# A change to a kernel

A Trainium2 kernel in raw Bass. Each change is traced through the code before it is run; then its result is given, and at the end why.

## The inputs

From the reference program:

~~~python
D_MODEL = 1024
BATCH = 1
SEQ = 4096
DEPTH = 1
DEC_BATCH = 1
DEC_SEQ = 64
PAST_LEN = 4096
CHUNK = 64
RET_HEADS = 4
RET_DK = D_MODEL // 8
RET_DV = D_MODEL // 8
RET_WIDTH = RET_HEADS * RET_DV
ATT_HEAD_DIM = 64
ATT_Q_HEADS = (D_MODEL // 2) // ATT_HEAD_DIM
ATT_KV_HEADS = 2
ATT_GROUP = ATT_Q_HEADS // ATT_KV_HEADS
ATT_WIDTH = ATT_Q_HEADS * ATT_HEAD_DIM
WINDOW = 128
MIX_WIDTH = RET_WIDTH + ATT_WIDTH
IN_WIDTH = (2 * RET_HEADS * RET_DK + RET_HEADS * RET_DV + RET_WIDTH
            + ATT_WIDTH + 2 * ATT_KV_HEADS * ATT_HEAD_DIM + ATT_WIDTH)
ROPE_BASE = 10000.0
NORM_EPS = 1e-6
GN_EPS = 1e-5
kernel_name = "hymba_retention_swa_sink_stream_step"
_drawn_inputs = setup_inputs
def setup_inputs(seed: int = 0) -> dict:
    key = jax.random.key(seed)
    ks = jax.random.split(key, 16)
    f = jnp.float32
    D = D_MODEL
    x_prompt = jax.random.normal(ks[0], (BATCH, SEQ, D), f)
    x_sample = jax.random.normal(ks[1], (DEC_BATCH, DEC_SEQ, D), f)
    c_prompt = jax.random.normal(ks[2], (BATCH, D), f)
    c_sample = jax.random.normal(ks[3], (DEC_BATCH, D), f)
    state_ret = 0.5 * jax.random.normal(ks[4], (DEPTH, DEC_BATCH, RET_HEADS, RET_DK, RET_DV), f)
    cache_k = jax.random.normal(ks[5], (DEPTH, DEC_BATCH, WINDOW, ATT_KV_HEADS, ATT_HEAD_DIM), f)
    cache_v = jax.random.normal(ks[6], (DEPTH, DEC_BATCH, WINDOW, ATT_KV_HEADS, ATT_HEAD_DIM), f)
    norm_g = 1.0 + 0.02 * jax.random.normal(ks[7], (DEPTH, D), f)
    w_ada = 0.5 * jax.random.normal(ks[8], (DEPTH, D, 3 * D), f) * D ** -0.5
    b_ada = 0.01 * jax.random.normal(ks[9], (DEPTH, 3 * D), f)
    w_in = jax.random.normal(ks[10], (DEPTH, D, IN_WIDTH), f) * D ** -0.5
    sink = 0.5 * jax.random.normal(ks[11], (DEPTH, ATT_Q_HEADS), f)
    w_out = jax.random.normal(ks[12], (DEPTH, MIX_WIDTH, D), f) * MIX_WIDTH ** -0.5
    final_g = 1.0 + 0.02 * jax.random.normal(ks[13], (D,), f)
    return {"x_prompt": x_prompt, "x_sample": x_sample, "c_prompt": c_prompt, "c_sample": c_sample,
            "state_ret": state_ret, "cache_k": cache_k, "cache_v": cache_v,
            "norm_g": norm_g, "w_ada": w_ada, "b_ada": b_ada, "w_in": w_in, "sink": sink,
            "w_out": w_out, "final_g": final_g}
def setup_inputs(seed=0):
    import zlib
    import numpy as np
    out = dict(_drawn_inputs(seed))
    spreads = {}
    factors = {'sink': 38.765, 'final_g': 7.524}
    for name, (base, spread) in spreads.items():
        noise = np.random.default_rng([zlib.crc32(name.encode()), seed]).standard_normal(out[name].shape)
        drawn = base * np.exp(spread * noise) if base else spread * noise
        out[name] = __import__('jax').numpy.asarray(drawn.astype(out[name].dtype))
    for name, factor in factors.items():
        out[name] = (out[name] * factor).astype(out[name].dtype)
    return out
~~~

## The kernel

This version passes the check below. Parts that the changes do not touch are left out, as marked.

~~~python
import itertools
from contextlib import ExitStack
import concourse.bass as bass
from concourse import mybir
F32 = mybir.dt.float32
F32R = mybir.dt.float32r
ALU = mybir.AluOpType
ACT = mybir.ActivationFunctionType
P = 128
D = 1024
KC = D // P
SEQ = 4096
NT = SEQ // P
SAMPLE = NT
HALF = P // 2
COLS = 512
RH = 4
DK = 128
HD = 64
QH = 8
IN_W = 3328
OFF_RQ, OFF_RK, OFF_RV, OFF_RG, OFF_AQ, OFF_KV, OFF_AG = 0, 512, 1024, 1536, 2048, 2560, 2816
KV = 256
NORM_EPS = 1e-6
GN_EPS = 1e-5
GAMMA = [1.0 - 2.0 ** (-5 - h) for h in range(RH)]
SCORE_SCALE = HD ** -0.5
MASKED = -1e30
def build_program(nc, x_prompt, x_sample, c_prompt, c_sample, state_ret, cache_k, cache_v, norm_g, w_ada,
# ... lines 30 to 34 left out
    with ctx:
        def sb(name, shape, dt=F32, where=ctx):
            return where.enter_context(nc.sbuf_tensor(name, shape, dt))
        def sem(name):
            return ctx.enter_context(nc.semaphore(name))
        wh = sb("wh", [P, 4, KC, COLS], F32R)
        wl = sb("wl", [P, 4, KC, COLS], F32R)
# ... lines 42 to 55 left out
        zero = small[:, 25:26]
# ... lines 57 to 97 left out
        squares = sb("squares", [P, D])
        aqk_row = sb("aqk_row", [P, 4, 160])
        aqk_f = sb("aqk_f", [P, 4, 5, 32])
        aq_h = sb("aq_h", [P, 4, P], F32R)
        aq_l = sb("aq_l", [P, 4, P], F32R)
        ak_h = sb("ak_h", [P, 3, P], F32R)
        ak_l = sb("ak_l", [P, 3, P], F32R)
        v_rows = [sb(f"v_row{u}", [P, P]) for u in range(2)]
        v_prev = sb("v_prev", [P, P])
        a_gates = [sb(f"a_gate{u}", [P, COLS]) for u in range(2)]
# ... lines 108 to 118 left out
        old_keys_t = old_k[:, 1]
# ... lines 120 to 132 left out
        bank = [ctx.enter_context(nc.psum_tensor(f"bank{i}", [P, COLS], F32)) for i in range(8)]
# ... lines 134 to 136 left out
        qv_b, kg_b, out0_b, out1_b = bank[0:4]
        s_banks = bank[4:8]
# ... lines 139 to 162 left out
        xb_loaded = [sem(f"xb{u}_loaded") for u in range(2)]
        y_stored = [sem(f"y{u}_stored") for u in range(2)]
        b_set, b_split, bh_hi, zb_ready = (sem(n) for n in ("b_set", "b_split", "bh_hi", "zb_ready"))
        kv_done, aq_done, qk_turned, qk_hi, qk_lo, v_shifted, old_turned = (
            sem(n) for n in ("kv_done", "aq_done", "qk_turned", "qk_hi", "qk_lo", "v_shifted", "old_turned"))
        aqk_stored, aqk_loaded, g_stored, g_loaded = (
            sem(n) for n in ("aqk_stored", "aqk_loaded", "g_stored", "g_loaded"))
        p_stored = [sem(f"p{half}_stored") for half in range(2)]
        p_loaded = [sem(f"p{half}_loaded") for half in range(2)]
        sb_ready, max_done, bias_done, sarg_done, exp_done, pt_done, pv_ready = (
            sem(n) for n in ("sb_ready", "max_done", "bias_done", "sarg_done", "exp_done", "pt_done", "pv_ready"))
        ag_tanh, ag_done, den_done, rden_done, gate_scaled, gate_turned, ya_done, ya_hi, ya_lo = (
            sem(n) for n in ("ag_tanh", "ag_done", "den_done", "rden_done", "gate_scaled", "gate_turned", "ya_done",
                             "ya_hi", "ya_lo"))
        yr_turned, first_masked = sem("yr_turned"), sem("first_masked")
        q_stored, q_loaded, q_turned = sem("q_stored"), sem("q_loaded"), sem("q_turned")
        k_stored, k_loaded = sem("k_stored"), sem("k_loaded")
        xn_stored, xp_loaded, x_turned = sem("xn_stored"), sem("xp_loaded"), sem("x_turned")
        yr_hi, yr_split, o0_ready, o1_ready, o0_read, o1_read, x0_added, x1_added = (
            sem(n) for n in ("yr_hi", "yr_split", "o0_ready", "o1_ready", "o0_read", "o1_read", "x0_added", "x1_added"))
# ... lines 183 to 185 left out
        def wait(eng, s, value):
            if not (isinstance(value, int) and value <= 0):
                eng.wait_ge(s, value)
# ... lines 189 to 202 left out
        N_EARLY = len(pieces)
# ... lines 204 to 248 left out
        def split_hi(act, n):
            arrived(act, n)
            free_of_phase_a(act, n)
            nc.scalar.activation(part_of(n, False), stage_view(n), ACT.Copy).then_inc(w_hi_done, 1)
# ... lines 253 to 256 left out
        FIRST_W, FIRST_GATE = KC, KC + 8
        B_KV, B_Q, B_GATE, B_OUT, B_OUT_LATE = N_EARLY, N_EARLY + 1, N_EARLY + 3, N_EARLY + 5, N_EARLY + 7
        def phase_tiles(eng, slot, last, lead=1):
            for t in range(2 * lead):
                slot(t // 2, t % 2)
            with eng.Fori(lead, NT // 2 - 1) as i:
                slot(i, 0)
                slot(i, 1)
            for t in range(NT - 2, last + 1):
                slot(t // 2, t % 2)
# ... lines 267 to 273 left out
            return (yh, yl) if static(i) and t == 1 else (hh0, hl0)
        def y_of(i, t):
            return (hh0, hl0) if static(i) and t == SAMPLE else (yh, yl)
        def key_slots(ak, u):
            return ak[:, 0:3:2, :] if u else ak[:, 1:2, :]
        def window(ak, rows, u, c):
            first = P * u + HALF * c
            return ak[rows, :, :].rearrange("p s r -> p (s r)")[:, first:first + 3 * HALF]
        def pair_of(aq, half):
            return aq[:, 2 * half:2 * half + 2, :].rearrange("p c (t l r) -> p (c t) l r", t=2, l=2)
        def quarter(cols, b):
            return cols[32 * b:32 * (b + 1)]
        def queries_f(half):
            return aqk_f[:, :, 2 * half:2 * half + 2, :]
        def weighed(i, t, c):
            second = kg_b if static(i) and (t == 0 or t >= NT - 1) else out0_b
            return (second if c else qv_b)[:, 0:KV]
        def v_of(i, u):
            return old_keys_t if static(i) and i == 0 and u == 0 else v_rows[u]
        def ag_bank(i, t):
            return (out0_b, out1_b)[t] if static(i) and t <= 1 else kg_b
        def static(i):
            return isinstance(i, int)
# ... lines 297 to 510 left out
        def _(pool):
# ... lines 512 to 518 left out
            def prep(i, u):
                t = 2 * i + u
                wait(pool, ssq_done, t + 1)
                nc.gpsimd.tensor_tensor(meansq, ssq[:, 0:1], norm_eps, ALU.add).then_inc(rstd_mean, 1)
                wait(pool, rstd_mean, t + 1)
                wait(pool, xn_done, t)
                nc.gpsimd.tensor_tensor(rstd, meansq, neg_half[:, 0:1], ALU.pow).then_inc(rstd_done, 1)
            def slot(i, u):
# ... lines 527 to 529 left out
                if not static(i) or t >= 1:
# ... lines 531 to 533 left out
                    wait(pool, gn_var_done, t)
                    nc.gpsimd.tensor_tensor(gn_rstd, gn_var, neg_half[:, 0:4], ALU.pow).then_inc(gn_rstd_done, 1)
                if static(i) and t == NT - 2:
                    pool.wait_ge(xn_done, NT)
                    nc.gpsimd.memset(xt0[0:HALF, :], 0.0).then_inc(b_set, 1)
            pool.wait_ge(const_set, 2)
            prep(0, 0)
            phase_tiles(pool, slot, SAMPLE + 1, lead=3)
            pool.wait_ge(out_ready, SAMPLE + 1)
            for ak in (ak_h, ak_l):
                nc.gpsimd.tensor_tensor(ak[:, 0, :], zero.to_broadcast([P, P]), zero.to_broadcast([P, P]), ALU.add)
            nc.gpsimd.memset(v_prev[:, :], 0.0).then_inc(b_set, 1)
            def slot_b(i, u):
                t = 2 * i + u
                if not static(i) or t >= 3:
                    wait(pool, fsq_done, t - 2)
                    wait(pool, fin_done, t - 3)
                    nc.gpsimd.tensor_tensor(meansq, ssq[:, 0:1], ssq[:, 1:2], ALU.add).then_inc(fsum_done, 1)
                    wait(pool, fsum_done, t - 2)
                    nc.gpsimd.tensor_tensor(meansq, meansq, norm_eps, ALU.add).then_inc(fmean_done, 1)
                    wait(pool, fmean_done, t - 2)
                    nc.gpsimd.tensor_tensor(rstd, meansq, neg_half[:, 0:1], ALU.pow).then_inc(frstd_done, 1)
                if static(i) and t == SAMPLE + 1:
                    pool.wait_ge(y_stored[0], 16 * (NT // 2))
                    nc.gpsimd.memset(xt0[0:HALF, :], 0.0).then_inc(b_set, 1)
                if not static(i) or 1 <= t < SAMPLE:
                    wait(pool, pv_ready, t)
                    nc.gpsimd.tensor_tensor(v_prev[:, :], (old_keys_t if static(i) and t == 1 else v_rows[1 - u])[:, :], zero.to_broadcast([P, P]),
                                            ALU.add).then_inc(v_shifted, 1)
            phase_tiles(pool, slot_b, SAMPLE + 3, lead=2)
        @block.scalar
        def _(act):
# ... lines 566 to 594 left out
            def split_hb(i, u):
                t = 2 * i + u
                wait(act, hb_loaded, 16 * (t + 1))
                if static(i) and t == 0:
                    act.wait_ge(za_ready, 4 * (SAMPLE + 1))
                if static(i) and t == 1:
                    act.wait_ge(out_ready, SAMPLE + 1)
                else:
                    wait(act, zb_ready, 3 if static(i) and t == 2 else 3 * t)
                nc.scalar.activation(h_of(i, t)[0][:, :, :], hf[:, :, :], ACT.Copy).then_inc(bh_hi, 1)
# ... lines 605 to 648 left out
            def softmax(i, u, half):
                t = 2 * i + u
                n = 2 * t + half + 1
                wait(act, bias_done, n)
                wait(act, pt_done, n - 2)
                p_out = p_in[:, half].rearrange("p b (g k c) -> p b g k c", g=2, k=3)
                for g in range(2):
                    scores_g = s_banks[2 * half + g]
                    for c in range(2):
                        m = 4 * half + 2 * g + c
                        whole, part = 2 * c * P, P + c * HALF
                        nc.scalar.activation(p_out[:, :, g, 2 * c, :],
                                             scores_g[:, whole:whole + P].rearrange("p (b c) -> p b c", b=4), ACT.Exp,
                                             bias=s_bias[:, m:m + 1], scale=SCORE_SCALE, accum_out=sums[:, m, 0:1])
                        nc.scalar.activation(p_out[:, 2 * c:2 * c + 2, g, 1, :],
                                             scores_g[:, part:part + HALF].rearrange("p (b c) -> p b c", b=2), ACT.Exp,
                                             bias=s_bias[:, m:m + 1], scale=SCORE_SCALE, accum_out=sums[:, m, 1:2])
                wait(act, sarg_done, n)
                nc.scalar.activation(sums[:, 4 * half:4 * half + 4, 2], sink_arg[:, 4 * half:4 * half + 4],
                                     ACT.Exp).then_inc(exp_done, 1)
            def kv_rows_out(i, u):
                t = 2 * i + u
                wait(act, zb_ready, 3 * t + 1)
                wait(act, qk_turned, t)
                if not (static(i) and t == 2):
                    wait(act, v_shifted, t - 1)
                rows = slice(HALF if static(i) and t == SAMPLE else 0, P)
                nc.scalar.activation(key_rows(rows), kg_b[rows, 0:P].rearrange("p (b c) -> p b c", b=4), ACT.Copy)
                nc.scalar.activation(v_of(i, u)[rows, :], kg_b[rows, P:2 * P], ACT.Copy).then_inc(kv_done, 1)
            def aq_rows_out(i, u):
                t = 2 * i + u
                wait(act, zb_ready, 3 * t + 2)
                for g in range(2):
                    last = nc.scalar.activation(aqk_row[:, 2 * g:2 * g + 2, 0:P].rearrange("p e (j c) -> p e j c", j=4),
                                                by_blocks(qv_b[:, g * KV:(g + 1) * KV]), ACT.Copy)
                last.then_inc(aq_done, 1)
            def gate_tanh(i, u):
                t = 2 * i + u
                wait(act, zb_ready, 3 * t + 3)
                wait(act, gate_turned, t - 1)
                for g in range(2):
                    cols = slice(g * KV, (g + 1) * KV)
                    last = nc.scalar.activation(blocked(a_gates[u][:, cols]), by_blocks(ag_bank(i, t)[:, cols]), ACT.Tanh, scale=0.5)
                last.then_inc(ag_tanh, 1)
            def gated_hi(i, t):
                wait(act, ya_done, t - 1)
                if static(i) and t == 2:
                    act.wait_ge(zb_ready, 3 * 2)
                wait(act, o1_ready, t - 2)
                nc.scalar.activation(y_of(i, t - 2)[0][:, 4:8, :].rearrange("p j (i r) -> p j i r", i=4),
                                     g_t[:, :, :, :].rearrange("p i j r -> p j i r"), ACT.Copy).then_inc(ya_hi, 1)
            def queries_hi(i, u):
                t = 2 * i + u
                wait(act, qk_turned, t + 1)
                wait(act, sb_ready, 2 * t)
                for half in range(2):
                    nc.scalar.activation(pair_of(aq_h, half), queries_f(half), ACT.Copy)
                if static(i) and t == SAMPLE:
                    act.wait_ge(old_turned, 1)
                    nc.scalar.activation(ak_h[:, 0, :], old_keys_t, ACT.Copy)
                nc.scalar.activation(key_slots(ak_h, u).rearrange("p s (i r) -> p s i r", i=4),
                                     aqk_f[:, :, 4, :].unsqueeze(1).to_broadcast([P, 1 + u, 4, 32]),
                                     ACT.Copy).then_inc(qk_hi, 1)
            def first_tiles():
                split_hb(1, 0)
                kv_rows_out(0, 1)
                aq_rows_out(0, 1)
                gate_tanh(0, 1)
                softmax(0, 0, 0)
                softmax(0, 0, 1)
                queries_hi(0, 1)
                kv_rows_out(1, 0)
                aq_rows_out(1, 0)
                softmax(0, 1, 0)
                softmax(0, 1, 1)
                gated_hi(1, 2)
                gate_tanh(1, 0)
                split_hb(1, 1)
                queries_hi(1, 0)
            def slot_b(i, u):
                t = 2 * i + u
                front = not static(i) or t <= SAMPLE
                mid = not static(i) or 1 <= t <= SAMPLE + 1
                back = not static(i) or 2 <= t <= SAMPLE + 2
                prev = (i + (u - 1) // 2, (u + 1) % 2)
                if static(i) and t in (1, 2):
                    if t == 1:
                        first_tiles()
                    return
                ending = static(i) and t == SAMPLE + 1
                def squares_of_row():
                    xr = xts[1 - u]
                    wait(act, x0_added, t - 2)
                    wait(act, fsum_done, t - 3)
                    nc.scalar.activation(squares[:, 0:COLS], xr[:, 0:COLS], ACT.Square, scale=D ** -0.5, accum_out=ssq[:, 0:1]).then_inc(fsq0_done, 1)
                    wait(act, x1_added, t - 2)
                    wait(act, fsq0_done, t - 2)
                    nc.scalar.activation(squares[:, COLS:D], xr[:, COLS:D], ACT.Square, scale=D ** -0.5, accum_out=ssq[:, 1:2]).then_inc(fsq_done, 1)
                if ending:
                    softmax(*prev, 0)
                    softmax(*prev, 1)
                elif not static(i) or t >= 3:
                    squares_of_row()
                if back:
                    gated_hi(i, t)
                if ending:
                    squares_of_row()
                elif mid:
                    softmax(*prev, 0)
                if front:
                    kv_rows_out(i, u)
                if mid and not ending:
                    softmax(*prev, 1)
                if front:
                    aq_rows_out(i, u)
                    if static(i) and t == 0:
                        split_hb(0, 1)
                    gate_tanh(i, u)
                if not static(i) or 2 <= t + 1 <= SAMPLE:
                    split_hb(i + (u + 1) // 2, (u + 1) % 2)
                if static(i) and t == 0:
                    for n in range(B_OUT_LATE, len(pieces)):
                        split_hi(act, n)
                if front:
                    queries_hi(i, u)
            phase_tiles(act, slot_b, SAMPLE + 3, lead=2)
        @block.vector
        def _(dve):
            V = nc.vector
# ... lines 778 to 780 left out
            tT = c_th.rearrange("p c k -> p k c")
            V.scalar_tensor_tensor(c_silu, tT, 1.0, cT, ALU.add, ALU.mult).then_inc(c_ready, 1)
            dve.wait_ge(c_ready, 1)
            V.tensor_scalar(c_wide[:, :, 0:2], c_silu, 0.5, None, ALU.mult)
# ... lines 785 to 800 left out
            def split_hb(i, u):
                t = 2 * i + u
                wait(dve, bh_hi, t + 1)
                V.tensor_tensor(h_of(i, t)[1][:, :, :], hf[:, :, :], h_of(i, t)[0][:, :, :].bitcast(F32),
                                ALU.subtract).then_inc(b_split, 1)
# ... lines 806 to 984 left out
            def turn_p(i, u, half):
                t = 2 * i + u
                wait(dve, p_loaded[half], 16 * (t + 1))
                wait(dve, pv_ready, t)
                V.transpose(s_row[:, half].rearrange("p b n -> p (b n)"),
                            p_in[:, half].rearrange("p b n -> p (b n)")).then_inc(pt_done, 1)
            def split_yr(i, u):
# ... lines 992 to 1009 left out
                else:
                    wait(dve, o1_ready, t)
                V.tensor_copy(y_hi[:, 0:4, :], turned[:, :, :]).then_inc(yr_hi, 1)
                wait(dve, yr_hi, t + 1)
                V.tensor_tensor(y_lo[:, 0:4, :], turned[:, :, :], y_hi[:, 0:4, :].bitcast(F32), ALU.subtract).then_inc(yr_split, 1)
            ya = g_t[:, :, :, :].rearrange("p i j r -> p j i r")
            def gated(i, t):
                wait(dve, pv_ready, t - 1)
                wait(dve, gate_turned, t - 1)
                for c in range(2):
                    ya_c = g_t[:, 2 * c:2 * c + 2, :, :].rearrange("p t (h l) r -> p h t (l r)", h=2)
                    last = V.tensor_tensor(ya_c, weighed(i, t - 2, c).rearrange("p (h t n) -> p h t n", h=2, t=2), ya_c, ALU.mult)
                last.then_inc(ya_done, 1)
            def gated_lo(i, t):
                wait(dve, ya_hi, t - 1)
                wait(dve, o1_ready, t - 2)
                y_hi, y_lo = y_of(i, t - 2)
                V.tensor_tensor(y_lo[:, 4:8, :].rearrange("p j (i r) -> p j i r", i=4), ya,
                                y_hi[:, 4:8, :].rearrange("p j (i r) -> p j i r", i=4).bitcast(F32),
                                ALU.subtract).then_inc(ya_lo, 1)
            def scale_gate(t, u):
                wait(dve, exp_done, 2 * t)
                wait(dve, gate_scaled, t - 1)
                V.tensor_reduce(den, sums, mybir.AxisListType.X, ALU.add).then_inc(den_done, 1)
                wait(dve, den_done, t)
                for c, b, l in itertools.product(range(2), repeat=3):
                    last = V.reciprocal(quarter(rden, 2 * c + b).rearrange("p (h l g) -> p h l g", h=2, l=2)[:, :, l, :],
                                        quarter(den, 2 * b + l).rearrange("p (h g c) -> p h g c", h=2, g=2)[:, :, :, c])
                last.then_inc(rden_done, 1)
                wait(dve, rden_done, t)
                wait(dve, ag_done, t)
                for b in range(4):
                    ag = heads(a_gates[1 - u][:, b * P:(b + 1) * P], 4)
                    r = rden.rearrange("p (j g) -> p g j", g=2)[:, b // 2, :].unsqueeze(2).to_broadcast([P, 4, 32])
                    last = V.scalar_tensor_tensor(ag, ag, 0.5, r, ALU.mult, ALU.mult)
                last.then_inc(gate_scaled, 1)
            def gate_of(i, u):
                t = 2 * i + u
                wait(dve, ag_tanh, t + 1)
                for b in range(4):
                    ag = heads(a_gates[u][:, b * P:(b + 1) * P], 4)
                    z = by_blocks(ag_bank(i, t)[:, (b // 2) * KV:(b // 2 + 1) * KV])[:, b % 2]
                    last = V.scalar_tensor_tensor(ag, ag, 1.0, z, ALU.add, ALU.mult)
                last.then_inc(ag_done, 1)
            def turn_queries(t):
                wait(dve, aqk_loaded, 16 * (t + 1))
                wait(dve, qk_hi, t)
                wait(dve, qk_lo, t)
                V.transpose(aqk_f[:, :, :, :].rearrange("p i j r -> p (i j r)"),
                            aqk_row[:, :, :].rearrange("p b n -> p (b n)")).then_inc(qk_turned, 1)
            def queries_lo(i, u):
                t = 2 * i + u
                wait(dve, qk_hi, t + 1)
                for half in range(2):
                    V.tensor_tensor(pair_of(aq_l, half), queries_f(half), pair_of(aq_h, half).bitcast(F32), ALU.subtract)
                if static(i) and t == SAMPLE:
                    dve.wait_ge(old_turned, 1)
                    V.tensor_tensor(ak_l[:, 0, :], old_keys_t, ak_h[:, 0, :].bitcast(F32), ALU.subtract)
                V.tensor_tensor(key_slots(ak_l, u).rearrange("p s (i r) -> p s i r", i=4),
                                aqk_f[:, :, 4, :].unsqueeze(1).to_broadcast([P, 1 + u, 4, 32]),
                                key_slots(ak_h, u).rearrange("p s (i r) -> p s i r", i=4).bitcast(F32),
                                ALU.subtract).then_inc(qk_lo, 1)
            def turn_gate(t, u):
                wait(dve, g_loaded, 16 * t)
                wait(dve, ya_lo, t - 1)
                wait(dve, ya_hi, t - 1)
                V.transpose(g_t[:, :, :, :].rearrange("p i j r -> p (i j r)"), a_gates[1 - u][:, :]).then_inc(gate_turned, 1)
# ... lines 1077 to 1094 left out
            def first_tiles():
                dve.wait_ge(fixed_loaded, 16)
                for b in range(4):
                    last = V.tensor_scalar(quarter(neg_sink, b).rearrange("p (h g c) -> p h g c", h=2, g=2),
                                           quarter(sinks, b).rearrange("p (g h l) -> p h g l", g=2, h=2)
                                           [:, :, :, b % 2:b % 2 + 1].to_broadcast([32, 2, 2, 2]), -1.0, None, ALU.mult)
                last.then_inc(const_set, 1)
                dve.wait_ge(const_set, 3)
                split_hb(1, 0)
                gate_of(0, 1)
                row_max(0, 0, 0)
                row_max(0, 0, 1)
                split_yr(0, 0)
                turn_queries(1)
                scale_gate(1, 1)
                queries_lo(0, 1)
                turn_p(0, 0, 0)
                row_max(0, 1, 0)
                turn_p(0, 0, 1)
                row_max(0, 1, 1)
                turn_gate(1, 1)
                gated(1, 2)
                gated_lo(1, 2)
                turn_queries(2)
                scale_gate(2, 0)
                gate_of(1, 0)
                split_hb(1, 1)
                queries_lo(1, 0)
                dve.wait_ge(out_tab_loaded, 32)
                first_out(1, 0)
                second_out(1, 0)
                turn_p(0, 1, 0)
                turn_p(0, 1, 1)
                turn_gate(2, 0)
            def slot_b(i, u):
# ... lines 1130 to 1168 left out
                if static(i) and t == NT - 1:
                    dve.wait_ge(cache_loaded, 8 * 16)
                    V.transpose(old_keys_t, old_keys).then_inc(old_turned, 1)
                if front:
                    turn_queries(t)
                    queries_lo(i, u)
                if back:
                    if static(i) and t == SAMPLE + 2:
                        dve.wait_ge(out_tab_loaded, 48)
# ... lines 1178 to 1187 left out
        def _(pe):
            mm = nc.tensor.matmul
            def dense(out, xh, xl, weights, part=(0, 1, 2), chunks=range(KC), first=True, last=True):
                w_hi, w_lo = weights
                passes = [(xh, w_hi), (xh, w_lo), (xl, w_hi)]
                for n in part:
                    a, b = passes[n]
                    for k in chunks:
                        ins = mm(out, a[:, k, :], b[:, k, :], start=first and n == part[0] and k == chunks[0],
                                 stop=last and n == part[-1] and k == chunks[-1])
                return ins
            def group(g):
                return wh[:, g], wl[:, g]
            def transpose_x(t):
                pe.wait_ge(xn_done, t + 1)
                for k in range(KC):
                    last = nc.tensor.transpose(x_banks[t][k // 4][:, (k % 4) * P:(k % 4 + 1) * P],
                                               xn[:, k * P:(k + 1) * P], ident[:, :])
                last.then_inc(x_transposed, 1)
# ... lines 1207 to 1339 left out
            def scores(i, u):
                t = 2 * i + u
                if static(i) and t == 0:
                    pe.wait_ge(b_set, 2)
                wait(pe, qk_hi, t + 1)
                wait(pe, qk_lo, t + 1)
                for half in range(2):
                    wait(pe, exp_done, 2 * (t - 1) + half + 1)
                    for c in range(2):
                        for n, (q, k) in enumerate(((aq_h, ak_h), (aq_h, ak_l), (aq_l, ak_h))):
                            for g in range(2):
                                rows = slice(g * HD, (g + 1) * HD)
                                last = mm(s_banks[2 * half + g][:, c * 3 * HALF:(c + 1) * 3 * HALF],
                                          q[rows, 2 * half + c, :],
                                          window(k, rows, u, c), start=n == 0, stop=n == 2, tile_position=(g * HD, 0))
                    last.then_inc(sb_ready, 1)
            def weigh(i, u):
                t = 2 * i + u
                if static(i) and t == SAMPLE:
                    pe.wait_ge(older_v_loaded, 32)
                    pe.wait_ge(newer_loaded, 32)
                else:
                    wait(pe, v_shifted, t)
                wait(pe, kv_done, t + 1)
                wait(pe, ag_done, SAMPLE + 1 if static(i) and t == NT - 1 else t + 1)
                wait(pe, o0_read, t)
                wait(pe, pt_done, 2 * t + 2)
                newer = v_of(i, u)
                p_t = s_row[:, :, :, :].rearrange("p h i (g k r) -> p (h i) g k r", g=2, k=3)
                for c in range(2):
                    v = newer if c else v_prev
                    for g in range(2):
                        cols = slice(g * HD, (g + 1) * HD)
                        mm(weighed(i, t, c)[cols, :], v[:, cols], p_t[:, :, g, 2 * c, :], start=True, stop=False,
                           tile_position=(0, g * HD))
                for g in range(2):
                    cols = slice(g * HD, (g + 1) * HD)
                    for c in range(2):
                        rows = slice(c * HALF, (c + 1) * HALF)
                        v = v_prev if c else newer
                        last = mm(weighed(i, t, c)[cols, :], v[rows, cols], p_t[rows, :, g, 1, :], start=False, stop=True,
                                  tile_position=(c * HALF, g * HD))
                last.then_inc(pv_ready, 1)
            def first_tiles():
                dense_kv(0, 1)
                pe.wait_ge(aq_done, 1)
                dense(qv_b[:, :], *h_of(0, 1), group(0)).then_inc(zb_ready, 1)
                dense(ag_bank(0, 1)[:, :], *h_of(0, 1), group(1)).then_inc(zb_ready, 1)
                scores(0, 0)
                dense_kv(1, 0)
                pe.wait_ge(aq_done, 2)
                dense(qv_b[:, :], *h_of(1, 2), group(0)).then_inc(zb_ready, 1)
                y = y_of(1, 0)
                pe.wait_ge(w_lo_done, len(split_pieces))
                pe.wait_ge(yr_split, 1)
                pe.wait_ge(ag_done, 2)
                dense(out0_b[:, :], *y, group(2), chunks=range(4), last=False)
                scores(0, 1)
                dense(out1_b[:, :], *y, group(3), chunks=range(4), last=False)
                pe.wait_ge(aq_done, 3)
                pe.wait_ge(kv_done, 3)
                weigh(0, 0)
                pe.wait_ge(ya_done, 1)
                dense(kg_b[:, :], *h_of(1, 2), group(1)).then_inc(zb_ready, 1)
                pe.wait_ge(ya_hi, 1)
                pe.wait_ge(ya_lo, 1)
                dense(out0_b[:, :], *y, group(2), chunks=range(4, 8), first=False).then_inc(o0_ready, 1)
                dense(out1_b[:, :], *y, group(3), chunks=range(4, 8), first=False).then_inc(o1_ready, 1)
                dense_kv(1, 1)
                weigh(0, 1)
            def slot_b(i, u):
                t = 2 * i + u
                front = not static(i) or 1 <= t <= SAMPLE
                mid = not static(i) or 1 <= t <= SAMPLE + 1
                back = not static(i) or 2 <= t <= SAMPLE + 2
                prev = (i + (u - 1) // 2, (u + 1) % 2)
                if static(i) and t in (1, 2):
                    if t == 1:
                        first_tiles()
                    return
                if mid and not (static(i) and t == SAMPLE + 1):
                    scores(*prev)
                if front:
                    if not (static(i) and t == 3):
                        dense_kv(i, u)
                    wait(pe, ya_done, t - 1)
                    wait(pe, aq_done, t)
                    dense(qv_b[:, :], *h_of(i, t), group(0)).then_inc(zb_ready, 1)
                    wait(pe, kv_done, t + 1)
                    dense(kg_b[:, :], *h_of(i, t), group(1)).then_inc(zb_ready, 1)
                if back:
                    y = y_of(i, t - 2)
                    wait(pe, yr_split, t - 1)
                    if not (static(i) and t > SAMPLE):
                        wait(pe, ya_hi, t - 1)
                        wait(pe, ya_lo, t - 1)
                        wait(pe, o0_read, t - 2)
                        dense(out0_b[:, :], *y, group(2)).then_inc(o0_ready, 1)
                        wait(pe, o1_read, t - 2)
                        if static(i) and t == SAMPLE:
                            dense(out1_b[:, :], *y, group(3), part=(0, 1), last=False)
                            scores(i, u)
                            dense(out1_b[:, :], *y, group(3), part=(2,), first=False).then_inc(o1_ready, 1)
                        else:
                            dense(out1_b[:, :], *y, group(3)).then_inc(o1_ready, 1)
                    else:
                        wait(pe, o0_read, t - 2)
                        dense(out0_b[:, :], *y, group(2), chunks=range(4), last=False)
                        wait(pe, o1_read, t - 2)
                        dense(out1_b[:, :], *y, group(3), chunks=range(4), last=False)
                        wait(pe, ya_hi, t - 1)
                        wait(pe, ya_lo, t - 1)
                        dense(out0_b[:, :], *y, group(2), chunks=range(4, 8), first=False).then_inc(o0_ready, 1)
                        dense(out1_b[:, :], *y, group(3), chunks=range(4, 8), first=False).then_inc(o1_ready, 1)
                if mid:
                    wait(pe, aq_done, t + 1 if front else t)
                    if not front:
                        wait(pe, ya_done, t - 1)
                    weigh(*prev)
# ... lines 1459 to 1475 left out
_OUTS = [("y_prompt", (SEQ, D), (1, SEQ, D)), ("y_sample", (HALF, D), (1, HALF, D)),
# ... lines 1477 to 1479 left out
_SHAPES = {"x_prompt": (SEQ, D), "x_sample": (HALF, D), "c_prompt": (1, D), "c_sample": (1, D),
           "state_ret": (RH, DK, DK), "cache_k": (P, P), "cache_v": (P, P), "norm_g": (1, D), "w_ada": (D, 3 * D),
           "b_ada": (1, 3 * D), "w_in": (D, IN_W), "sink": (1, QH), "w_out": (D, D), "final_g": (1, D)}
def kernel(**inputs):
# ... lines 1484 to 1490 left out
    for name, a in given.items():
        arrays["in_" + name] = a
        args.append(nc.dram_tensor("in_" + name, a.shape, F32, kind="ExternalInput").ap())
    for i, (name, shape, _) in enumerate(_OUTS):
        args.append(nc.dram_tensor(f"out_{i}", shape, F32, kind="ExternalOutput").ap())
    args.append(nc.dram_tensor("xn_scratch", (NT + 1, P, D), F32, kind="Internal").ap())
    args.append(nc.dram_tensor("q_scratch", (NT + 1, P, COLS), F32, kind="Internal").ap())
    args.append(nc.dram_tensor("k_scratch", (NT + 1, P, COLS), F32, kind="Internal").ap())
    args.append(nc.dram_tensor("aqk_scratch", (NT + 1, P, 4 * 160), F32, kind="Internal").ap())
    args.append(nc.dram_tensor("p_scratch", (2 * (NT + 1), P, 4 * 3 * HALF), F32, kind="Internal").ap())
    args.append(nc.dram_tensor("g_scratch", (NT + 1, P, COLS), F32, kind="Internal").ap())
    args.append(nc.dram_tensor("h_scratch", (NT + 1, P, D), F32, kind="Internal").ap())
    args.append(nc.dram_tensor("yr_scratch", (NT + 1, P, COLS), F32, kind="Internal").ap())
    args.append(nc.dram_tensor("gate_scratch", (2, D), F32, kind="Internal").ap())
# ... lines 1505 to 1508 left out
~~~

## The check

Each version is built for the chip and then run in the instruction-level simulator with its race detector on. The run must end, and the outputs must be finite and agree with the reference within bounds. A version can fail by a data race, a semaphore race, a deadlock, NaN or inf, wrong values, a read of memory that it has not written, or a refusal by the build. The simulator fills memory that was never written with NaN and refuses most reads of bytes that still belong to an earlier tile. The race detector takes semaphore waits and drains, with what follows from them, as order. Queue order serves between TensorE's matmuls and transposes, except in the row-tile case below; on another engine it does not order a compute instruction's write after an earlier compute instruction's read, whatever the distance. It also counts as data races, when nothing orders them, two engines on one PSUM bank and 32-partition quadrant, reads included; two matmuls from different row tiles of one tiling mode into one bank and quadrant; and two Pool instructions in which different Q7 cores both read or both write the same 16 partitions, the cores being counted from each operand's start partition. A wait on an engine's compute instruction covers its earlier compute instructions. Most reads of SBUF or PSUM bytes last written under another tensor's name are refused, padding included.

## Change 1, to the kernel above

~~~diff
--- before.py
+++ after.py
@@ -98,10 +98,9 @@
         squares = sb("squares", [P, D])
         aqk_row = sb("aqk_row", [P, 4, 160])
         aqk_f = sb("aqk_f", [P, 4, 5, 32])
-        aq_h = sb("aq_h", [P, 4, P], F32R)
-        aq_l = sb("aq_l", [P, 4, P], F32R)
-        ak_h = sb("ak_h", [P, 3, P], F32R)
-        ak_l = sb("ak_l", [P, 3, P], F32R)
+        keys = sb("keys", [P, 3, P])
+        weighed = sb("weighed", [P, COLS])
+        below_phase_a = sb("below_phase_a", [P, 7, P])
         v_rows = [sb(f"v_row{u}", [P, P]) for u in range(2)]
         v_prev = sb("v_prev", [P, P])
         a_gates = [sb(f"a_gate{u}", [P, COLS]) for u in range(2)]
@@ -163,8 +162,8 @@
         xb_loaded = [sem(f"xb{u}_loaded") for u in range(2)]
         y_stored = [sem(f"y{u}_stored") for u in range(2)]
         b_set, b_split, bh_hi, zb_ready = (sem(n) for n in ("b_set", "b_split", "bh_hi", "zb_ready"))
-        kv_done, aq_done, qk_turned, qk_hi, qk_lo, v_shifted, old_turned = (
-            sem(n) for n in ("kv_done", "aq_done", "qk_turned", "qk_hi", "qk_lo", "v_shifted", "old_turned"))
+        kv_done, aq_done, qk_turned, keys_set, v_shifted, old_turned = (
+            sem(n) for n in ("kv_done", "aq_done", "qk_turned", "keys_set", "v_shifted", "old_turned"))
         aqk_stored, aqk_loaded, g_stored, g_loaded = (
             sem(n) for n in ("aqk_stored", "aqk_loaded", "g_stored", "g_loaded"))
         p_stored = [sem(f"p{half}_stored") for half in range(2)]
@@ -174,6 +173,7 @@
         ag_tanh, ag_done, den_done, rden_done, gate_scaled, gate_turned, ya_done, ya_hi, ya_lo = (
             sem(n) for n in ("ag_tanh", "ag_done", "den_done", "rden_done", "gate_scaled", "gate_turned", "ya_done",
                              "ya_hi", "ya_lo"))
+        weighed_sum = sem("weighed_sum")
         yr_turned, first_masked = sem("yr_turned"), sem("first_masked")
         q_stored, q_loaded, q_turned = sem("q_stored"), sem("q_loaded"), sem("q_turned")
         k_stored, k_loaded = sem("k_stored"), sem("k_loaded")
@@ -274,20 +274,17 @@
             return (yh, yl) if static(i) and t == 1 else (hh0, hl0)
         def y_of(i, t):
             return (hh0, hl0) if static(i) and t == SAMPLE else (yh, yl)
-        def key_slots(ak, u):
-            return ak[:, 0:3:2, :] if u else ak[:, 1:2, :]
-        def window(ak, rows, u, c):
+        def key_slots(u):
+            return keys[:, 0:3:2, :] if u else keys[:, 1:2, :]
+        def window(rows, u, c):
             first = P * u + HALF * c
-            return ak[rows, :, :].rearrange("p s r -> p (s r)")[:, first:first + 3 * HALF]
-        def pair_of(aq, half):
-            return aq[:, 2 * half:2 * half + 2, :].rearrange("p c (t l r) -> p (c t) l r", t=2, l=2)
+            return keys[rows, :, :].rearrange("p s r -> p (s r)")[:, first:first + 3 * HALF]
         def quarter(cols, b):
             return cols[32 * b:32 * (b + 1)]
-        def queries_f(half):
-            return aqk_f[:, :, 2 * half:2 * half + 2, :]
-        def weighed(i, t, c):
-            second = kg_b if static(i) and (t == 0 or t >= NT - 1) else out0_b
-            return (second if c else qv_b)[:, 0:KV]
+        def queries(rows, half, b):
+            return aqk_f[rows, b, 2 * half:2 * half + 2, :].rearrange("p l r -> p (l r)")
+        def half_banks(i, t):
+            return qv_b, (kg_b if static(i) and (t == 0 or t >= NT - 1) else out0_b)
         def v_of(i, u):
             return old_keys_t if static(i) and i == 0 and u == 0 else v_rows[u]
         def ag_bank(i, t):
@@ -540,8 +537,7 @@
             prep(0, 0)
             phase_tiles(pool, slot, SAMPLE + 1, lead=3)
             pool.wait_ge(out_ready, SAMPLE + 1)
-            for ak in (ak_h, ak_l):
-                nc.gpsimd.tensor_tensor(ak[:, 0, :], zero.to_broadcast([P, P]), zero.to_broadcast([P, P]), ALU.add)
+            nc.gpsimd.memset(keys[:, 0, :], 0.0)
             nc.gpsimd.memset(v_prev[:, :], 0.0).then_inc(b_set, 1)
             def slot_b(i, u):
                 t = 2 * i + u
@@ -697,18 +693,16 @@
                 wait(act, o1_ready, t - 2)
                 nc.scalar.activation(y_of(i, t - 2)[0][:, 4:8, :].rearrange("p j (i r) -> p j i r", i=4),
                                      g_t[:, :, :, :].rearrange("p i j r -> p j i r"), ACT.Copy).then_inc(ya_hi, 1)
-            def queries_hi(i, u):
+            def place_keys(i, u):
                 t = 2 * i + u
                 wait(act, qk_turned, t + 1)
                 wait(act, sb_ready, 2 * t)
-                for half in range(2):
-                    nc.scalar.activation(pair_of(aq_h, half), queries_f(half), ACT.Copy)
                 if static(i) and t == SAMPLE:
                     act.wait_ge(old_turned, 1)
-                    nc.scalar.activation(ak_h[:, 0, :], old_keys_t, ACT.Copy)
-                nc.scalar.activation(key_slots(ak_h, u).rearrange("p s (i r) -> p s i r", i=4),
+                    nc.scalar.activation(keys[:, 0, :], old_keys_t, ACT.Copy)
+                nc.scalar.activation(key_slots(u).rearrange("p s (i r) -> p s i r", i=4),
                                      aqk_f[:, :, 4, :].unsqueeze(1).to_broadcast([P, 1 + u, 4, 32]),
-                                     ACT.Copy).then_inc(qk_hi, 1)
+                                     ACT.Copy).then_inc(keys_set, 1)
             def first_tiles():
                 split_hb(1, 0)
                 kv_rows_out(0, 1)
@@ -716,7 +710,7 @@
                 gate_tanh(0, 1)
                 softmax(0, 0, 0)
                 softmax(0, 0, 1)
-                queries_hi(0, 1)
+                place_keys(0, 1)
                 kv_rows_out(1, 0)
                 aq_rows_out(1, 0)
                 softmax(0, 1, 0)
@@ -724,7 +718,7 @@
                 gated_hi(1, 2)
                 gate_tanh(1, 0)
                 split_hb(1, 1)
-                queries_hi(1, 0)
+                place_keys(1, 0)
             def slot_b(i, u):
                 t = 2 * i + u
                 front = not static(i) or t <= SAMPLE
@@ -770,7 +764,7 @@
                     for n in range(B_OUT_LATE, len(pieces)):
                         split_hi(act, n)
                 if front:
-                    queries_hi(i, u)
+                    place_keys(i, u)
             phase_tiles(act, slot_b, SAMPLE + 3, lead=2)
         @block.vector
         def _(dve):
@@ -1016,9 +1010,13 @@
             def gated(i, t):
                 wait(dve, pv_ready, t - 1)
                 wait(dve, gate_turned, t - 1)
+                upper, lower = half_banks(i, t - 2)
+                V.tensor_tensor(weighed[:, :], upper[:, :], lower[:, :], ALU.add).then_inc(weighed_sum, 1)
+                dve.wait_ge(weighed_sum, t - 1)
                 for c in range(2):
                     ya_c = g_t[:, 2 * c:2 * c + 2, :, :].rearrange("p t (h l) r -> p h t (l r)", h=2)
-                    last = V.tensor_tensor(ya_c, weighed(i, t - 2, c).rearrange("p (h t n) -> p h t n", h=2, t=2), ya_c, ALU.mult)
+                    w_c = weighed[:, c * KV:(c + 1) * KV].rearrange("p (h t n) -> p h t n", h=2, t=2)
+                    last = V.tensor_tensor(ya_c, w_c, ya_c, ALU.mult)
                 last.then_inc(ya_done, 1)
             def gated_lo(i, t):
                 wait(dve, ya_hi, t - 1)
@@ -1053,22 +1051,10 @@
                 last.then_inc(ag_done, 1)
             def turn_queries(t):
                 wait(dve, aqk_loaded, 16 * (t + 1))
-                wait(dve, qk_hi, t)
-                wait(dve, qk_lo, t)
+                wait(dve, keys_set, t)
+                wait(dve, sb_ready, 2 * t)
                 V.transpose(aqk_f[:, :, :, :].rearrange("p i j r -> p (i j r)"),
                             aqk_row[:, :, :].rearrange("p b n -> p (b n)")).then_inc(qk_turned, 1)
-            def queries_lo(i, u):
-                t = 2 * i + u
-                wait(dve, qk_hi, t + 1)
-                for half in range(2):
-                    V.tensor_tensor(pair_of(aq_l, half), queries_f(half), pair_of(aq_h, half).bitcast(F32), ALU.subtract)
-                if static(i) and t == SAMPLE:
-                    dve.wait_ge(old_turned, 1)
-                    V.tensor_tensor(ak_l[:, 0, :], old_keys_t, ak_h[:, 0, :].bitcast(F32), ALU.subtract)
-                V.tensor_tensor(key_slots(ak_l, u).rearrange("p s (i r) -> p s i r", i=4),
-                                aqk_f[:, :, 4, :].unsqueeze(1).to_broadcast([P, 1 + u, 4, 32]),
-                                key_slots(ak_h, u).rearrange("p s (i r) -> p s i r", i=4).bitcast(F32),
-                                ALU.subtract).then_inc(qk_lo, 1)
             def turn_gate(t, u):
                 wait(dve, g_loaded, 16 * t)
                 wait(dve, ya_lo, t - 1)
@@ -1107,7 +1093,6 @@
                 split_yr(0, 0)
                 turn_queries(1)
                 scale_gate(1, 1)
-                queries_lo(0, 1)
                 turn_p(0, 0, 0)
                 row_max(0, 1, 0)
                 turn_p(0, 0, 1)
@@ -1119,7 +1104,6 @@
                 scale_gate(2, 0)
                 gate_of(1, 0)
                 split_hb(1, 1)
-                queries_lo(1, 0)
                 dve.wait_ge(out_tab_loaded, 32)
                 first_out(1, 0)
                 second_out(1, 0)
@@ -1171,7 +1155,6 @@
                     V.transpose(old_keys_t, old_keys).then_inc(old_turned, 1)
                 if front:
                     turn_queries(t)
-                    queries_lo(i, u)
                 if back:
                     if static(i) and t == SAMPLE + 2:
                         dve.wait_ge(out_tab_loaded, 48)
@@ -1196,6 +1179,11 @@
                         ins = mm(out, a[:, k, :], b[:, k, :], start=first and n == part[0] and k == chunks[0],
                                  stop=last and n == part[-1] and k == chunks[-1])
                 return ins
+            def dense_both(yh_, yl_, chunks):
+                for n, (a, w) in enumerate(((yh_, wh), (yh_, wl), (yl_, wh))):
+                    for k in chunks:
+                        for g, out in ((2, out0_b), (3, out1_b)):
+                            mm(out[:, :], a[:, k, :], w[:, g, k, :], start=n == 0 and k == chunks[0], stop=False)
             def group(g):
                 return wh[:, g], wl[:, g]
             def transpose_x(t):
@@ -1341,19 +1329,20 @@
                 t = 2 * i + u
                 if static(i) and t == 0:
                     pe.wait_ge(b_set, 2)
-                wait(pe, qk_hi, t + 1)
-                wait(pe, qk_lo, t + 1)
-                for half in range(2):
-                    wait(pe, exp_done, 2 * (t - 1) + half + 1)
-                    for c in range(2):
-                        for n, (q, k) in enumerate(((aq_h, ak_h), (aq_h, ak_l), (aq_l, ak_h))):
-                            for g in range(2):
-                                rows = slice(g * HD, (g + 1) * HD)
-                                last = mm(s_banks[2 * half + g][:, c * 3 * HALF:(c + 1) * 3 * HALF],
-                                          q[rows, 2 * half + c, :],
-                                          window(k, rows, u, c), start=n == 0, stop=n == 2, tile_position=(g * HD, 0))
-                    last.then_inc(sb_ready, 1)
-            def weigh(i, u):
+                wait(pe, keys_set, t + 1)
+                wait(pe, exp_done, 2 * t)
+                pe.wait_ge(b_set, 2)
+                score_rounds(u)
+            def score_rounds(u):
+                for half, c in itertools.product(range(2), repeat=2):
+                    for e, g in itertools.product(range(2), repeat=2):
+                        rows = slice(g * HD, (g + 1) * HD)
+                        last = mm(s_banks[2 * half + g][e * HALF:(e + 1) * HALF, c * 3 * HALF:(c + 1) * 3 * HALF],
+                                  queries(rows, half, 2 * c + e), window(rows, u, c), start=True, stop=True,
+                                  tile_position=(g * HD, e * HALF))
+                    if c == 1:
+                        last.then_inc(sb_ready, 1)
+            def weigh_ready(i, u):
                 t = 2 * i + u
                 if static(i) and t == SAMPLE:
                     pe.wait_ge(older_v_loaded, 32)
@@ -1364,22 +1353,36 @@
                 wait(pe, ag_done, SAMPLE + 1 if static(i) and t == NT - 1 else t + 1)
                 wait(pe, o0_read, t)
                 wait(pe, pt_done, 2 * t + 2)
+            def weigh_rounds(i, u):
+                t = 2 * i + u
                 newer = v_of(i, u)
                 p_t = s_row[:, :, :, :].rearrange("p h i (g k r) -> p (h i) g k r", g=2, k=3)
-                for c in range(2):
-                    v = newer if c else v_prev
+                upper, lower = half_banks(i, t)
+                first, second = slice(0, HALF), slice(HALF, P)
+                c0, c1 = slice(0, KV), slice(KV, COLS)
+                for u_cols, u_v, u_k, u_start, l_cols, l_v, l_k, l_start in (
+                        (c0, v_prev, 0, True, c0, v_prev, 0, True),
+                        (c0, newer, 1, False, c1, v_prev, 1, True),
+                        (c1, newer, 2, True, c1, newer, 2, False)):
                     for g in range(2):
-                        cols = slice(g * HD, (g + 1) * HD)
-                        mm(weighed(i, t, c)[cols, :], v[:, cols], p_t[:, :, g, 2 * c, :], start=True, stop=False,
-                           tile_position=(0, g * HD))
-                for g in range(2):
-                    cols = slice(g * HD, (g + 1) * HD)
-                    for c in range(2):
-                        rows = slice(c * HALF, (c + 1) * HALF)
-                        v = v_prev if c else newer
-                        last = mm(weighed(i, t, c)[cols, :], v[rows, cols], p_t[rows, :, g, 1, :], start=False, stop=True,
-                                  tile_position=(c * HALF, g * HD))
+                        dims = slice(g * HD, (g + 1) * HD)
+                        mm(upper[dims, u_cols], u_v[first, dims], p_t[first, :, g, u_k, :], start=u_start,
+                           stop=u_k > 0, tile_position=(0, g * HD))
+                        last = mm(lower[dims, l_cols], l_v[second, dims], p_t[second, :, g, l_k, :], start=l_start,
+                                  stop=l_k != 1, tile_position=(HALF, g * HD))
                 last.then_inc(pv_ready, 1)
+            def weigh(i, u):
+                weigh_ready(i, u)
+                weigh_rounds(i, u)
+            def attention_ready(i, u):
+                t = 2 * i + u
+                weigh_ready(i + (u - 1) // 2, (u + 1) % 2)
+                wait(pe, aq_done, t + 1)
+                wait(pe, keys_set, t + 1)
+                wait(pe, exp_done, 2 * t)
+            def attend(i, u):
+                weigh_rounds(i + (u - 1) // 2, (u + 1) % 2)
+                score_rounds(u)
             def first_tiles():
                 dense_kv(0, 1)
                 pe.wait_ge(aq_done, 1)
@@ -1417,7 +1420,7 @@
                     if t == 1:
                         first_tiles()
                     return
-                if mid and not (static(i) and t == SAMPLE + 1):
+                if static(i) and t == 3:
                     scores(*prev)
                 if front:
                     if not (static(i) and t == 3):
@@ -1441,17 +1444,26 @@
                             scores(i, u)
                             dense(out1_b[:, :], *y, group(3), part=(2,), first=False).then_inc(o1_ready, 1)
                         else:
-                            dense(out1_b[:, :], *y, group(3)).then_inc(o1_ready, 1)
+                            dense(out1_b[:, :], *y, group(3), part=(0, 1), last=False)
+                            dense(out1_b[:, :], *y, group(3), part=(2,), chunks=range(KC - 1), first=False, last=False)
+                            attention_ready(i, u)
+                            dense(out1_b[:, :], *y, group(3), part=(2,), chunks=(KC - 1,), first=False).then_inc(o1_ready, 1)
                     else:
                         wait(pe, o0_read, t - 2)
-                        dense(out0_b[:, :], *y, group(2), chunks=range(4), last=False)
-                        wait(pe, o1_read, t - 2)
-                        dense(out1_b[:, :], *y, group(3), chunks=range(4), last=False)
+                        if t == SAMPLE + 2:
+                            wait(pe, o1_read, t - 2)
+                            dense_both(*y, range(4))
+                        else:
+                            dense(out0_b[:, :], *y, group(2), chunks=range(4), last=False)
+                            wait(pe, o1_read, t - 2)
+                            dense(out1_b[:, :], *y, group(3), chunks=range(4), last=False)
                         wait(pe, ya_hi, t - 1)
                         wait(pe, ya_lo, t - 1)
                         dense(out0_b[:, :], *y, group(2), chunks=range(4, 8), first=False).then_inc(o0_ready, 1)
                         dense(out1_b[:, :], *y, group(3), chunks=range(4, 8), first=False).then_inc(o1_ready, 1)
-                if mid:
+                if mid and (not static(i) or t < SAMPLE):
+                    attend(i, u)
+                elif mid:
                     wait(pe, aq_done, t + 1 if front else t)
                     if not front:
                         wait(pe, ya_done, t - 1)
~~~

### Trace

**Step 1. The diff, hunk by hunk.**
- SBUF: `aq_h`, `aq_l`, `ak_h`, `ak_l` (14 × P floats per partition) become `keys` (3P), `weighed` (4P), `below_phase_a` (7P).
- Semaphores: `qk_hi` and `qk_lo` become `keys_set`; `weighed_sum` is new.
- Helpers: `key_slots` and `window` act on `keys`; `queries` slices `aqk_f`; `half_banks` returns two PSUM banks.
- Pool: one memset of `keys[:, 0, :]` replaces two adds.
- ACT: `place_keys` replaces `queries_hi` at three calls.
- DVE: `gated` adds two banks into `weighed`, then multiplies; `turn_queries` waits on `keys_set` and `sb_ready`; `queries_lo` and its three calls are gone.
- PE: `dense_both`, `score_rounds`, `weigh_ready`, `weigh_rounds`, `attention_ready` and `attend` are new; scores of tile t move into slot t.

**Step 2. Space.** 14P floats leave and 3P + 4P + 7P = 14P arrive, so later addresses do not move.

**Step 3. Who writes `keys` before the first read?** The Pool memset of slot 0 precedes the `v_prev` memset, whose increment takes `b_set` to 2. `scores` holds `pe.wait_ge(b_set, 2)`. Tile 0 (u=0) writes slot 1 and reads columns 0 to 255, which are slots 0 and 1. Tile 1 (u=1) writes slots 0 and 2 and reads columns 128 to 383, slots 1 and 2. Tile 2 rewrites slot 1 after `wait(act, sb_ready, 4)`, which means tile 1's scores are complete. Every byte has a writer.

**Step 4. Is `aqk_f` rewritten while PE still reads queries?** PE now reads `aqk_f` itself. `turn_queries(t)` waits `sb_ready` 2t, which covers both halves of tile t-1, and `keys_set` t, which covers ACT's key read. The transpose is closed against both readers.

**Step 5. Score matmuls: different row tiles in one bank and quadrant?** Row tile is g·64 and the bank is `s_banks[2 * half + g]`. A bank sees only one g, and `e` picks the partition half through column tile 64e. In a bank, c=1's `start=True` clears bits over the same quadrants as c=0, but c=0's single-matmul group is finished, and clearing leaves data. Query block `2 * c + e` is 2 × 32 = 64 columns, giving 64 output partitions, as needed. The operands are F32 on both sides, and `exp_done` 2t frees the banks. This closes.

**Step 6. `weigh_rounds` arithmetic and banks.** Upper uses row tile 0 into `qv_b`; lower uses row tile 64 into `kg_b` or `out0_b`, so row tiles do not share a bank.
- Upper: c0 gets v_prev k=0 (start), then newer k=1 (accumulate); c1 gets newer k=2 (start).
- Lower: c0 gets v_prev k=0 (start, stop); c1 gets v_prev k=1 (start), then newer k=2.

The new start on c1 clears bits over a bank whose c0 group is closed. The old code formed c0 as full k=0 plus rows 0 to 63 of k=1 with newer, and c1 as full k=2 plus rows 64 to 127 of k=1 with v_prev. Upper plus lower gives exactly those sums, provided both addends are really added.

**Step 7. Is the addition legal for its engine?** The line is `V.tensor_tensor(weighed[:, :], upper[:, :], lower[:, :], ALU.add)`, with `upper, lower = half_banks(i, t - 2)`. For tile 0 the inputs are `qv_b` and `kg_b`; for tile 5, `qv_b` and `out0_b`; for tile 32, `qv_b` and `kg_b`. The source is `qv_b, kg_b, out0_b, out1_b = bank[0:4]`, and `bank` is `nc.psum_tensor`. Both tensor inputs are therefore in PSUM on every trip.

The Trainium skill (PSUM) states that a VectorE instruction may take at most one tensor input from PSUM, and that with two, the second is read as zeros with no error. The old `gated` took one bank and one SBUF operand (`g_t`). The other printed PSUM reader, `gate_of`, pairs a bank with `a_gates` in SBUF.

By that rule, `weighed` equals `upper` alone. The lost part is the second 64 keys of every window: for c0, v_prev rows 64 to 127; for c1, v_prev rows 64 to 127 under k=1 and newer rows 64 to 127. That is roughly half of the softmax mass. The denominator in `scale_gate` still comes from all exponentials in `sums`, so the attention half of the mix is finite but far off in `y_prompt` and `y_sample`.

**Step 8. Does order around `weighed` hold?** `dve.wait_ge(weighed_sum, t - 1)` follows the add, with count 1 at t=2, so the read after write is ordered. For the next overwrite, `gated` waits `gate_turned`; that transpose waited `ya_hi`, which ACT raises after `ya_done`. The earlier multiplies have finished.

**Step 9. Bank reuse.** PE rewrites `qv_b` only after `wait(pe, ya_done, t - 1)`. In slot 32 that count is 31, covering tile 30's read of `out0_b`; tiles 31 and 32 use `kg_b`, so the tail's early `out0_b` matmuls meet no reader there. `weigh_ready` waits `o0_read` t before writing `out0_b`. No conflict appears.

**Step 10. Can the moved waits cycle?** `attention_ready` sits before the last matmul that raises `o1_ready`, and waits `pt_done` 2t, `aq_done` t+1, `keys_set` t+1 and `exp_done` 2t. On ACT, `gated_hi(t)` needs `ya_done` t-1 and `o1_ready` t-2, and `place_keys(t)` follows `split_hb(t+1)`, which needs `zb_ready` 3(t+1), raised earlier in the slot. At t=3, `scores(*prev)` for tile 2 comes first, so `sb_ready` 6 is reachable. On DVE the place of `turn_p` relative to `second_out` in `slot_b` is left out; if it followed, `o1_ready` and `pt_done` would wait on each other. That remains unsettled.

**Step 11. `dense_both`.** At SAMPLE+2 it starts both banks with chunks 0 to 3 and `stop=False`; later chunks 4 to 7 use `first=False`. Each bank receives all three passes. Correct.

**Step 12. Weighing.** The one fault certain from printed lines is the two-PSUM add, met first at tile 0 and on every schedule. Since the skill says that nothing reports it, the expected symptom is wrong finite values; a build refusal is the nearest alternative, and a cycle through the unseen DVE order a further one. The forecast is wrong values.

Verdict before the run: it gives wrong values (chance of passing: 14 in 100).

### Result

The version was refused by the build.

~~~text
AssertionError: tensor_tensor: in0 and in1 cannot both be in PSUM; an instruction reads at most one non-scalar input from PSUM (copy one to SBUF first)
  line 261, in phase_tiles: slot(t // 2, t % 2)
  line 1122, in slot_b: first_tiles()
  line 1101, in first_tiles: gated(1, 2)
  line 1014, in gated: V.tensor_tensor(weighed[:, :], upper[:, :], lower[:, :], ALU.add).then_inc(weighed_sum, 1)
~~~

## Why change 1 failed

Another version passed the same check. Against the failing version (the hunks that bear on the fault; 2 others are left out):

~~~diff
--- before.py
+++ after.py
@@ -99,8 +99,7 @@
         aqk_row = sb("aqk_row", [P, 4, 160])
         aqk_f = sb("aqk_f", [P, 4, 5, 32])
         keys = sb("keys", [P, 3, P])
-        weighed = sb("weighed", [P, COLS])
-        below_phase_a = sb("below_phase_a", [P, 7, P])
+        below_phase_a = sb("below_phase_a", [P, 11, P])
         v_rows = [sb(f"v_row{u}", [P, P]) for u in range(2)]
         v_prev = sb("v_prev", [P, P])
         a_gates = [sb(f"a_gate{u}", [P, COLS]) for u in range(2)]
@@ -173,7 +172,7 @@
         ag_tanh, ag_done, den_done, rden_done, gate_scaled, gate_turned, ya_done, ya_hi, ya_lo = (
             sem(n) for n in ("ag_tanh", "ag_done", "den_done", "rden_done", "gate_scaled", "gate_turned", "ya_done",
                              "ya_hi", "ya_lo"))
-        weighed_sum = sem("weighed_sum")
+        outer_weighed, banks_swapped = sem("outer_weighed"), sem("banks_swapped")
         yr_turned, first_masked = sem("yr_turned"), sem("first_masked")
         q_stored, q_loaded, q_turned = sem("q_stored"), sem("q_loaded"), sem("q_turned")
         k_stored, k_loaded = sem("k_stored"), sem("k_loaded")
@@ -283,8 +282,9 @@
             return cols[32 * b:32 * (b + 1)]
         def queries(rows, half, b):
             return aqk_f[rows, b, 2 * half:2 * half + 2, :].rearrange("p l r -> p (l r)")
-        def half_banks(i, t):
-            return qv_b, (kg_b if static(i) and (t == 0 or t >= NT - 1) else out0_b)
+        def weighed(i, t, c):
+            second = kg_b if static(i) and (t == 0 or t >= NT - 1) else out0_b
+            return (second if c else qv_b)[:, 0:KV]
         def v_of(i, u):
             return old_keys_t if static(i) and i == 0 and u == 0 else v_rows[u]
         def ag_bank(i, t):
@@ -1010,13 +1010,9 @@
             def gated(i, t):
                 wait(dve, pv_ready, t - 1)
                 wait(dve, gate_turned, t - 1)
-                upper, lower = half_banks(i, t - 2)
-                V.tensor_tensor(weighed[:, :], upper[:, :], lower[:, :], ALU.add).then_inc(weighed_sum, 1)
-                dve.wait_ge(weighed_sum, t - 1)
                 for c in range(2):
                     ya_c = g_t[:, 2 * c:2 * c + 2, :, :].rearrange("p t (h l) r -> p h t (l r)", h=2)
-                    w_c = weighed[:, c * KV:(c + 1) * KV].rearrange("p (h t n) -> p h t n", h=2, t=2)
-                    last = V.tensor_tensor(ya_c, w_c, ya_c, ALU.mult)
+                    last = V.tensor_tensor(ya_c, weighed(i, t - 2, c).rearrange("p (h t n) -> p h t n", h=2, t=2), ya_c, ALU.mult)
                 last.then_inc(ya_done, 1)
             def gated_lo(i, t):
                 wait(dve, ya_hi, t - 1)
@@ -1353,27 +1349,31 @@
                 wait(pe, ag_done, SAMPLE + 1 if static(i) and t == NT - 1 else t + 1)
                 wait(pe, o0_read, t)
                 wait(pe, pt_done, 2 * t + 2)
-            def weigh_rounds(i, u):
+            def weigh_round(i, u, n):
                 t = 2 * i + u
                 newer = v_of(i, u)
                 p_t = s_row[:, :, :, :].rearrange("p h i (g k r) -> p (h i) g k r", g=2, k=3)
-                upper, lower = half_banks(i, t)
+                c, first_v, first_k, second_v, second_k = ((0, v_prev, 0, newer, 2), (0, newer, 1, v_prev, 1),
+                                                           (1, newer, 2, v_prev, 0))[n]
                 first, second = slice(0, HALF), slice(HALF, P)
-                c0, c1 = slice(0, KV), slice(KV, COLS)
-                for u_cols, u_v, u_k, u_start, l_cols, l_v, l_k, l_start in (
-                        (c0, v_prev, 0, True, c0, v_prev, 0, True),
-                        (c0, newer, 1, False, c1, v_prev, 1, True),
-                        (c1, newer, 2, True, c1, newer, 2, False)):
-                    for g in range(2):
-                        dims = slice(g * HD, (g + 1) * HD)
-                        mm(upper[dims, u_cols], u_v[first, dims], p_t[first, :, g, u_k, :], start=u_start,
-                           stop=u_k > 0, tile_position=(0, g * HD))
-                        last = mm(lower[dims, l_cols], l_v[second, dims], p_t[second, :, g, l_k, :], start=l_start,
-                                  stop=l_k != 1, tile_position=(HALF, g * HD))
-                last.then_inc(pv_ready, 1)
+                for g in range(2):
+                    dims = slice(g * HD, (g + 1) * HD)
+                    mm(weighed(i, t, c)[dims, :], first_v[first, dims], p_t[first, :, g, first_k, :], start=n == 0,
+                       stop=n == 2, tile_position=(0, g * HD))
+                    last = mm(weighed(i, t, 1 - c)[dims, :], second_v[second, dims], p_t[second, :, g, second_k, :],
+                              start=n == 0, stop=n == 2, tile_position=(HALF, g * HD))
+                return last
+            def weigh_outer(i, u):
+                weigh_round(i, u, 0)
+                weigh_round(i, u, 1).then_inc(outer_weighed, 1)
+            def weigh_inner(i, u):
+                wait(pe, outer_weighed, 2 * i + u + 1)
+                pe.sem_inc(banks_swapped, 1)
+                weigh_round(i, u, 2).then_inc(pv_ready, 1)
             def weigh(i, u):
                 weigh_ready(i, u)
-                weigh_rounds(i, u)
+                weigh_outer(i, u)
+                weigh_inner(i, u)
             def attention_ready(i, u):
                 t = 2 * i + u
                 weigh_ready(i + (u - 1) // 2, (u + 1) % 2)
~~~

The deciding rule is in the message: `tensor_tensor` cannot take `in0` and `in1` both from PSUM. The Trainium skill's PSUM page gives the same limit of one PSUM tensor input for a VectorE instruction.

`half_banks` returns `qv_b` and either `kg_b` or `out0_b`. All of these come from `bank`, made with `nc.psum_tensor`. `gated` passes both to `V.tensor_tensor(weighed[:, :], upper[:, :], lower[:, :], ALU.add)`. The traceback meets this at the first call, `gated(1, 2)` in the vector `first_tiles`. There `half_banks(1, 0)` gives `qv_b` and `kg_b`, and the assertion stops the build.

The add existed because `weigh_rounds` kept the sums of the two row tiles in separate banks. The repair removes that need. `weigh_round` accumulates both row halves of each `c` into `weighed(i, t, c)`, the row tiles changing banks only after `wait(pe, outer_weighed, 2 * i + u + 1)`. `gated` is back to one PSUM bank times `ya_c`, a view of `g_t`, as in the first kernel. This cures the fault, because the instruction with two PSUM inputs is gone.

On a chip. The build refuses this version, so no program exists and nothing reaches a chip.

The trace in hindsight. Step 7 found the instruction, its operands and the limit; its "By that rule, `weighed` equals `upper` alone" holds only for an instruction that runs. Step 12 went wrong at "Since the skill says that nothing reports it, the expected symptom is wrong finite values". It took "no error", said of an instruction that runs, to mean that the builder would also stay silent. Nothing printed supported that. `bank` with `half_banks` showed an operand pair that breaks a stated limit, which the build can refuse. Step 12 ranked the refusal only as "the nearest alternative".

Step 7 also miscounts when it says "the second 64 keys of every window". By its own listing, `lower` holds 64 of the 192 keys for c0 and 128 of 192 for c1. Half is right only over both together.

Whether the cycle left open in step 10 was a second fault is not shown. The build stopped before any run, and the printed lines of the passing version do not include its calls in `slot_b`.

To carry over. When a change makes a VectorE `tensor_tensor` combine two PSUM banks, check where both inputs live. An operand pair that breaks the limit of one PSUM tensor input for a VectorE instruction should be forecast as a build refusal before its numeric effect is worked out.
